# A change to a kernel

A Trainium2 kernel in Tile. Each change is traced through the code before it is run; then its result is given, and at the end why.

## The inputs

From the reference program:

~~~python
D_MODEL = 1024
BATCH = 1
SEQ = 1024
DEPTH = 2
ATTN_HEADS = 4
HEAD_DIM = 64
ATTN_W = ATTN_HEADS * 2 * HEAD_DIM
ROT_DIM = HEAD_DIM // 4
ROPE_THETA = 500000.0
Q_BLOCK = 128
CONV_W = 512
CONV_K = 31
D_FF = ((int(math.ceil(8 * D_MODEL / 3)) + 255) // 256) * 256
N_BRANCH = 2
Q_OFF = 0
K_OFF = Q_OFF + ATTN_W
V_OFF = K_OFF + ATTN_W
C_OFF = V_OFF + ATTN_W
G_OFF = C_OFF + 2 * CONV_W
N_IN = G_OFF + N_BRANCH * D_MODEL
N_MOD = 6
kernel_name = "gated_parallel_diffattn_conformer_hybrid"
_drawn_inputs = setup_inputs
def setup_inputs(seed: int = 0) -> dict:
    key = jax.random.key(seed)
    ks = jax.random.split(key, 24)
    f32 = jnp.float32
    def nrm(k, shape, s):
        return jax.random.normal(k, shape, f32) * s
    L = DEPTH
    return {
        "x": nrm(ks[0], (BATCH, SEQ, D_MODEL), 1.0),
        "c": nrm(ks[1], (BATCH, D_MODEL), 1.0),
        "positions": jnp.broadcast_to(jnp.arange(SEQ, dtype=jnp.int32)[None, :], (BATCH, SEQ)),
        "ada_w": nrm(ks[2], (L, D_MODEL, N_MOD * D_MODEL), 0.1 * D_MODEL ** -0.5),
        "ada_b": nrm(ks[3], (L, N_MOD * D_MODEL), 0.01),
        "norm1_g": 1.0 + nrm(ks[4], (L, D_MODEL), 0.01),
        "w_in": nrm(ks[5], (L, D_MODEL, N_IN), D_MODEL ** -0.5),
        "lambda_q1": nrm(ks[6], (L, HEAD_DIM), 0.1),
        "lambda_k1": nrm(ks[7], (L, HEAD_DIM), 0.1),
        "lambda_q2": nrm(ks[8], (L, HEAD_DIM), 0.1),
        "lambda_k2": nrm(ks[9], (L, HEAD_DIM), 0.1),
        "subln_g": 1.0 + nrm(ks[10], (L, 2 * HEAD_DIM), 0.01),
        "w_attn_o": nrm(ks[11], (L, ATTN_W, D_MODEL), ATTN_W ** -0.5),
        "dw_conv_w": nrm(ks[12], (L, CONV_K, 1, CONV_W), CONV_K ** -0.5),
        "dw_conv_b": nrm(ks[13], (L, CONV_W), 0.01),
        "conv_ln_g": 1.0 + nrm(ks[14], (L, CONV_W), 0.01),
        "conv_ln_b": nrm(ks[15], (L, CONV_W), 0.01),
        "w_conv_o": nrm(ks[16], (L, CONV_W, D_MODEL), CONV_W ** -0.5),
        "w_out": nrm(ks[17], (L, D_MODEL, D_MODEL), D_MODEL ** -0.5),
        "norm2_g": 1.0 + nrm(ks[18], (L, D_MODEL), 0.01),
        "w_ffn_in": nrm(ks[19], (L, D_MODEL, 2 * D_FF), D_MODEL ** -0.5),
        "w_ffn_out": nrm(ks[20], (L, D_FF, D_MODEL), D_FF ** -0.5),
        "final_g": 1.0 + nrm(ks[21], (D_MODEL,), 0.01),
    }
def setup_inputs(seed=0):
    import zlib
    import numpy as np
    out = dict(_drawn_inputs(seed))
    spreads = {}
    factors = {'norm1_g': 6.129,
     'lambda_q2': 5.18,
     'subln_g': 21.958,
     'dw_conv_b': 5.976,
     'conv_ln_g': 27.513,
     'conv_ln_b': 25.007,
     'norm2_g': 6.241,
     'final_g': 30.188}
    for name, (base, spread) in spreads.items():
        noise = np.random.default_rng([zlib.crc32(name.encode()), seed]).standard_normal(out[name].shape)
        drawn = base * np.exp(spread * noise) if base else spread * noise
        out[name] = __import__('jax').numpy.asarray(drawn.astype(out[name].dtype))
    for name, factor in factors.items():
        out[name] = (out[name] * factor).astype(out[name].dtype)
    return out
~~~

## The kernel

This version passes the check below. Parts that the changes do not touch are left out, as marked.

~~~python
import itertools
import math
from collections import deque
from contextlib import ExitStack
import numpy as np
import concourse.bass as bass
from concourse import mybir
F32 = mybir.dt.float32
F32R = mybir.dt.float32r
I32 = mybir.dt.int32
AF = mybir.ActivationFunctionType
ALU = mybir.AluOpType
AX = mybir.AxisListType
PSUM = bass.MemoryType.PSUM
DRAM = bass.MemoryType.DRAM
P = 128
D = 1024
T = 1024
L = 2
KT = D // P
HF = 512
HEADS = 4
D_FF = 2816
FT = D_FF // P
CONV_K = 31
AP_F = True
POOL_C = [(1, 1), (2, 1), (3, 1)]
GATES = [[0] * 8 + [3], [0] * 8 + [3], [0] * 8 + [4], [0] * 8 + [6]]
NCH = 4
CHUNKS = [3, 3, 3, 3, 3, 3, 2, 2]
VW = 48 + 16 + 1 + NCH * CONV_K + 12
VB_ADA, VB_G1, VB_G2, VB_SUB, VB_CW = 0, 48, 56, 64, 65
VB_CB = VB_CW + NCH * CONV_K
VB_LG = VB_CB + 4
VB_LB = VB_LG + 4
SWAP8 = [i ^ 8 for i in range(32)]
MAGIC = 12582912.0
# ... lines 38 to 51 left out
def trunk(tc, a):
    nc = tc.nc
    V, G, S, PE, DQ = nc.vector, nc.gpsimd, nc.scalar, nc.tensor, nc.sync
    top = ExitStack()
    def pool(name, bufs=1, side="left", **k):
        return tc.tile_pool(name=name, bufs=bufs, side=side, reuse_waits="tile", **k)
    cp = top.enter_context(pool("const"))
    sm = top.enter_context(pool("small"))
    wp = top.enter_context(pool("wstream"))
    hp = top.enter_context(pool("hbuf"))
    cvp = top.enter_context(pool("conv"))
    ntp = top.enter_context(pool("ntemp"))
    dr = top.enter_context(tc.tile_pool(name="scratch", bufs=1, space=DRAM))
    pm = top.enter_context(tc.tile_pool(name="pmain", bufs=2, space=PSUM))
    psc = top.enter_context(tc.tile_pool(name="pscore", bufs=2, space=PSUM))
    p1p = top.enter_context(tc.tile_pool(name="pone", bufs=2, space=PSUM))
    def p1(name, w=HF):
        return p1p.tile([P, w], F32, tag="p1", name=name)
    def nt(name, w=HF, dt=F32):
        return ntp.tile([P, w], dt, tag="nt", name=name, bufs=5)
    def pmt(name):
        return pm.tile([P, HF], F32, tag="pm", name=name)
    def psct(name):
        return psc.tile([P, T], F32, tag="sc", name=name, bufs=2)[:, 0:HF]
    def small(name, w, bufs=4, dt=F32):
        return sm.tile([P, w], dt, tag=name, name=name, bufs=bufs)
    xpool = ExitStack()
    xp = xpool.enter_context(pool("x", side="right"))
    xs = [xp.tile([P, T], F32, tag=f"x{j}", name=f"x{j}") for j in range(KT)]
    for j in range(KT):
        DQ.dma_start(xs[j], a["xT"][j])
    ident = cp.tile([P, P], F32, name="ident")
# ... lines 84 to 86 left out
    vec = cp.tile([P, L * VW + 8], F32, name="vec")
    DQ.dma_start(vec, a["vec"])
    invf = cp.tile([P, 1], F32, name="invf")
    DQ.dma_start(invf, a["invf"])
    pos_i = cp.tile([P, 64], I32, name="pos_i")
    DQ.dma_start(pos_i, a["pos"])
    ones = cp.tile([P, P], F32, name="ones")
    G.memset(ones, 1.0)
    nhalf = cp.tile([P, 8], F32, name="nhalf")
    G.memset(nhalf, -0.5)
    ident_r = cp.tile([P, P], F32R, name="ident_r")
    V.tensor_copy(ident_r, ident)
    negm_r = cp.tile([P, P], F32R, name="negm_r")
    V.tensor_copy(negm_r, negm)
    def vcol(l, base, j=0):
        o = l * VW + base + j
        return vec[:, o:o + 1]
    FG = L * VW
    def wslab(src, nk, pl=None):
        w = nk * P
        raw = wp.tile([P, w], F32, tag="wraw", name="wraw", bufs=2)
        DQ.dma_start(raw, src)
        wh, wl = ((pl or wp).tile([P, w], F32R, tag=n, name=n, bufs=2) for n in ("wh", "wl"))
        S.copy(wh, raw)
        G.tensor_tensor(wl, raw, wh.bitcast(F32), op=ALU.subtract)
        return wh, wl
    def linear_half(ps, w, rhs, nk, hf):
        wh, wl = w
        for k in range(nk):
            wc = slice(k * P, (k + 1) * P)
            PE.matmul(ps, wh[:, wc], rhs(0, k, hf), start=(k == 0), stop=False)
            PE.matmul(ps, wh[:, wc], rhs(1, k, hf), start=False, stop=False)
        for k in range(nk):
            wc = slice(k * P, (k + 1) * P)
            PE.matmul(ps, wl[:, wc], rhs(0, k, hf), start=False, stop=(k == nk - 1))
    bg = deque()
    def tick():
        if bg:
            bg.popleft()()
    def linear(w, rhs, nk, evac, name, hfs=(0, 1), pst=pmt):
        tick()
        for hf in hfs:
            ps = pst(name)
            linear_half(ps, w, rhs, nk, hf)
            evac(hf, slice(hf * HF, hf * HF + HF), ps)
    modb = [cp.tile([P, 48], F32, name=f"mod{l}") for l in range(L)]
    acol = [[cp.tile([P, 8], F32, name=f"acol{l}_{n}") for n in range(2)] for l in range(L)]
    gcol = [[cp.tile([P, 8], F32, name=f"gcol{l}_{n}") for n in range(2)] for l in range(L)]
    def silu_c(pl, bufs):
        cb = pl.tile([P, D], F32, tag="adraw", name="cb", bufs=bufs)
        cs = pl.tile([P, D], F32, name="cs", bufs=1)
        DQ.dma_start(cb, a["cb"])
        S.activation(cs, cb, AF.Sigmoid)
        V.tensor_tensor(cs, cs, cb, op=ALU.mult)
        return cs
    def ada_col(l, t, cs, pl, bufs, on_pool=False):
        raw = pl.tile([P, D], F32, tag="adraw", name="adraw", bufs=bufs)
        DQ.dma_start(raw, a["ada_w"][l, t])
        m = modb[l][:, t:t + 1]
        if on_pool:
            G.tensor_tensor(raw, raw, cs, op=ALU.mult)
            S.activation(raw, raw, AF.Copy, accum_out=m)
        else:
            V.scalar_tensor_tensor(raw, raw, 1.0, cs, op0=ALU.mult, op1=ALU.mult, accum_out=m)
        V.tensor_tensor(m, m, vcol(l, t), op=ALU.add)
        b, j = divmod(t, KT)
        if b % 3 == 1:
            n = b // 3
            V.scalar_tensor_tensor(acol[l][n][:, j:j + 1], m, 1.0, vcol(l, VB_G2 if n else VB_G1, j),
                                   op0=ALU.add, op1=ALU.mult)
        elif b % 3 == 2:
            V.tensor_scalar(gcol[l][b // 3][:, j:j + 1], m, 1.0, None, op0=ALU.add)
    Ct = cp.tile([P, T], F32, name="Ct")
    St = cp.tile([P, T], F32, name="St")
    def rope_tables():
        W = 64
        tmp = nt("ropetmp")
        ang, acc, sn, cs = (tmp[:, i * W:(i + 1) * W] for i in range(4))
        hl, t2 = tmp[:, 4 * W:6 * W], tmp[:, 6 * W:8 * W]
        t = t2[:, 0:W]
        ns = ang
        r2 = small("roper", 2 * W, 1)
        ahr = small("ahr", W, 1, F32R)
        V.tensor_copy(ang, pos_i)
        V.tensor_scalar(ang, ang, invf, None, op0=ALU.mult)
        V.tensor_copy(ahr, ang)
        V.tensor_copy(hl[:, 0:W], ahr.bitcast(F32))
        V.tensor_tensor(hl[:, W:], ang, hl[:, 0:W], op=ALU.subtract)
        def reduce1(x, r):
            G.tensor_scalar(r, x, MAGIC, None, op0=ALU.add)
            G.tensor_scalar(r, r, MAGIC, None, op0=ALU.subtract)
            G.tensor_tensor(x, x, r, op=ALU.subtract)
        r = r2[:, 0:W]
        first = True
        for c in reversed(INV2PI):
            G.tensor_scalar(t2, hl, c, None, op0=ALU.mult)
            reduce1(t2, r2)
            reduce1(t2, r2)
            for piece in (t2[:, W:], t2[:, 0:W]):
                if first:
                    G.tensor_copy(acc, piece)
                    first = False
                else:
                    G.tensor_tensor(acc, acc, piece, op=ALU.add)
                    reduce1(acc, r)
        S.activation(sn, acc, AF.Sin, scale=2.0 * math.pi)
        G.tensor_scalar(t, acc, 0.25, None, op0=ALU.add)
        reduce1(t, r)
        S.activation(cs, t, AF.Sin, scale=2.0 * math.pi)
        G.tensor_scalar(ns, sn, -1.0, None, op0=ALU.mult)
        d3 = dr.tile([3, P, W], F32, name="ropescr")
        for i, x in enumerate((cs, sn, ns)):
            DQ.dma_start(d3[i], x)
        G.memset(Ct, 1.0)
        G.memset(St, 0.0)
        def rows(i):
            return d3[i].rearrange("(f c) w -> f (c w)", f=8)
        for base in (0, 64):
            DQ.dma_start(Ct[base:base + 8, :], rows(0))
            DQ.dma_start(Ct[base + 8:base + 16, :], rows(0))
            DQ.dma_start(St[base:base + 8, :], rows(2))
            DQ.dma_start(St[base + 8:base + 16, :], rows(1))
    nlam = cp.tile([P, L], F32, name="nlam")
    subg = cp.tile([P, L], F32, name="subg")
    def lambdas():
        lv = nt("lv", 512)
        DQ.dma_start(lv, a["lamv"])
        pr = nt("pr", 256)
        lv4 = lv.rearrange("p (l q d) -> p l q d", l=L, q=4)
        d = cp.tile([P, 4], F32, name="lamd")
        for l in range(L):
            li = 0.8 - 0.6 * math.exp(-0.3 * l)
            for n in range(2):
                i = l * 2 + n
                V.tensor_tensor(pr[:, i * 64:i * 64 + 64], lv4[:, l, 2 * n, :],
                                lv4[:, l, 2 * n + 1, :], op=ALU.mult)
                V.reduce_sum(d[:, i:i + 1], pr[:, i * 64:i * 64 + 64], axis=AX.X)
            V.tensor_scalar(subg[:, l:l + 1], vcol(l, VB_SUB), 1.0 - li, None, op0=ALU.mult)
        S.activation(d, d, AF.Exp)
        for l in range(L):
            li = 0.8 - 0.6 * math.exp(-0.3 * l)
            V.tensor_tensor(nlam[:, l:l + 1], d[:, 2 * l + 1:2 * l + 2], d[:, 2 * l:2 * l + 1],
                            op=ALU.subtract)
            V.tensor_scalar(nlam[:, l:l + 1], nlam[:, l:l + 1], li, None, op0=ALU.subtract)
    def sum_sq(Sq, xs, hf, j, E=None):
        hs = slice(hf * HF, hf * HF + HF)
        if j == 0:
            S.activation(Sq, xs[j][:, hs], AF.Square)
        else:
            t = nt("sqt")
            S.activation(t, xs[j][:, hs], AF.Square)
            (E or V).tensor_tensor(Sq, Sq, t, op=ALU.add)
    def rstd_diag(Sq, inv_n, eps, pst, nq, dg):
        for q in range(nq):
            PE.matmul(pst[:, q:q + 1], Sq[:, q * P:(q + 1) * P], ones[:, 0:1], start=True, stop=True)
        ms = small("ms", 4)[:, 0:nq]
        V.tensor_scalar(ms, pst[:, 0:nq], inv_n, eps, op0=ALU.mult, op1=ALU.add)
        G.tensor_tensor(ms, ms, nhalf[:, 0:nq], op=ALU.pow)
        for q in range(nq):
            V.tensor_scalar(dg[:, q * P:(q + 1) * P], ident, ms[:, q:q + 1], None, op0=ALU.mult)
        return dg
    def rstd_spread(dg, pb, nq):
        for q in range(nq):
            PE.matmul(pb[:, q * P:(q + 1) * P], ones, dg[:, q * P:(q + 1) * P], start=True, stop=True)
        return pb
    def rstd_bcast(Sq, inv_n, eps, name):
        return rstd_spread(rstd_diag(Sq, inv_n, eps, p1("pst"), 4, nt("dg")), p1(name), 4)
    def hparts(name):
        return [hp.tile([P, KT, HF], F32R, tag="H", name=f"{name}{p}", bufs=4) for p in "hl"]
    def norm_half(xs, hf, pb, ac, bc, name, on_pool=False):
        hh, hl = hparts(name)
        hs = slice(hf * HF, hf * HF + HF)
        for j in range(KT):
            t = nt("ntt")
            V.scalar_tensor_tensor(t, xs[j][:, hs], ac[:, j:j + 1], pb, op0=ALU.mult, op1=ALU.mult)
            if on_pool:
                S.activation(t, t, AF.Identity, bias=bc[:, j:j + 1])
                S.copy(hh[:, j, :], t)
                G.tensor_tensor(hl[:, j, :], t, hh[:, j, :].bitcast(F32), op=ALU.subtract)
            else:
                S.activation(hh[:, j, :], t, AF.Identity, bias=bc[:, j:j + 1])
                V.scalar_tensor_tensor(hl[:, j, :], t, bc[:, j:j + 1], hh[:, j, :].bitcast(F32),
                                       op0=ALU.add, op1=ALU.subtract)
        return hh, hl
    def project_head(l, hd, A, hrhs):
        qs, ks = {}, {}
        def rotate(hs, ps):
            t1 = A.tile([P, HF], F32, tag="rt", name="t1", bufs=4)
            t2 = A.tile([P, HF], F32, tag="rt", name="t2", bufs=4)
            V.stream_shuffle(t1, ps, SWAP8)
            V.tensor_tensor(t2, ps, Ct[:, hs], op=ALU.mult)
            G.tensor_tensor(t1, t1, St[:, hs], op=ALU.mult)
            G.tensor_tensor(t2, t2, t1, op=ALU.add)
            return t2
        def evac_k(hf, hs, ps):
            t2 = rotate(hs, ps)
            for c in range(2):
                src = t2[c * 64:c * 64 + 64, :]
                st = A.tile([P, HF], F32R, tag="ks", name="kst", bufs=8)
                hi = st[c * 64:c * 64 + 64, :]
                S.copy(hi, src)
                V.tensor_tensor(st[(1 - c) * 64:(1 - c) * 64 + 64, :], src, hi.bitcast(F32),
                                op=ALU.subtract)
                ks[(c, hf)] = st
        def evac_q(hf, hs, ps):
            t2 = rotate(hs, ps)
            for c in range(2):
                src = t2[c * 64:c * 64 + 64, :]
                th = A.tile([P, HF], F32R, tag="qs", name="qsh", bufs=12)
                tl = A.tile([P, HF], F32R, tag="qs", name="qsl", bufs=12)
                for r in range(2):
                    S.copy(th[r * 64:r * 64 + 64, :], src)
                for r in range(2):
                    V.tensor_tensor(tl[r * 64:r * 64 + 64, :], src,
                                    th[c * 64:c * 64 + 64, :].bitcast(F32), op=ALU.subtract)
                qs[(c, 0, hf)] = th
                qs[(c, 1, hf)] = tl
        vs = A.tile([P, KT, 2, P], F32R, tag="vs", name="vs", bufs=1)
        def evac_v(hf, hs, ps):
            vf = A.tile([P, HF], F32, tag="rt", name="vf", bufs=4)
            S.copy(vf, ps)
            pt = p1("pvt")
            for q in range(4):
                PE.transpose(pt[:, q * P:(q + 1) * P], vf[:, q * P:(q + 1) * P], ident)
            pt3 = pt.rearrange("p (t d) -> p t d", d=P)
            hi, lo = (vs[:, hf * 4:hf * 4 + 4, i, :] for i in range(2))
            S.copy(hi, pt3)
            V.tensor_tensor(lo, pt3, hi.bitcast(F32), op=ALU.subtract)
        linear(wslab(a["w_in"][l, 4 + hd], KT), hrhs, KT, evac_k, "pk")
        linear(wslab(a["w_in"][l, hd], KT), hrhs, KT, evac_q, "pq")
        linear(wslab(a["w_in"][l, 8 + hd], KT), hrhs, KT, evac_v, "pv")
        return qs, ks, vs
    def attend_head(l, A, qkv, oT, filler):
        qs, ks, vs = qkv
        for hf in range(2):
            pot = None
            o4 = A.tile([P, HF], F32, tag="o4", name="o4", bufs=1)
            for ii in range(4):
                i = hf * 4 + ii
                filler(i)
                n = (i + 1) * P
                qc = slice(ii * P, ii * P + P)
                es = []
                sx = small("sx", 2)
                for c in range(2):
                    ps = psc.tile([P, T], F32, tag="sc", name="psc", bufs=2)
                    for n0 in range(0, n, HF):
                        n1 = min(n, n0 + HF)
                        last = n1 == n
                        PE.matmul(ps[:, n0:n1], qs[(c, 0, hf)][:, qc], ks[(c, n0 // HF)][:, 0:n1 - n0],
                                  start=True, stop=False)
                        PE.matmul(ps[:, n0:n1], qs[(c, 1, hf)][:, qc], ks[(c, n0 // HF)][:, 0:n1 - n0],
                                  start=False, stop=not last)
                    PE.matmul(ps[:, n - P:n], ident_r, negm_r, start=False, stop=True)
                    mx = small("mx", 1)
                    V.reduce_max(mx, ps[:, 0:n], axis=AX.X)
                    nb = small("nb", 1)
                    V.tensor_scalar(nb, mx, -0.125, None, op0=ALU.mult)
                    e = A.tile([P, T], F32, tag="e", name="e", bufs=3)
                    S.activation(e[:, 0:n], ps[:, 0:n], AF.Exp, bias=nb, scale=0.125,
                                 accum_out=sx[:, c:c + 1])
                    es.append(e)
                r = small("r", 2)
                V.reciprocal(r, sx)
                f = small("f", 1)
                V.tensor_scalar(f, sx[:, 0:1], r[:, 1:2], nlam[:, l:l + 1], op0=ALU.mult, op1=ALU.mult)
                at = es[0]
                V.scalar_tensor_tensor(at[:, 0:n], es[1][:, 0:n], f, at[:, 0:n],
                                       op0=ALU.mult, op1=ALU.add)
                po = p1("po", 2 * P)
                for n0 in range(0, n, HF):
# ... lines 358 to 361 left out
                    ath = A.tile([P, HF], F32R, tag="ath", name="ath", bufs=2)
                    atl = A.tile([P, HF], F32R, tag="atl", name="atl", bufs=2)
# ... lines 364 to 384 left out
    xd = dr.tile([KT, P, T], F32, name="xd")
    ud = dr.tile([NCH, P, T], F32, name="ud")
    cd = dr.tile([NCH, P, T], F32, name="cd")
    zd = dr.tile([NCH, P, T], F32, name="zd")
    gd = dr.tile([2 * KT, P, T], F32, name="gd")
    def glu_pool():
        st = ExitStack()
        return st, st.enter_context(pool("glu"))
    def glu_slab(l, i, pl):
        return wslab(a["w_in"][l, (16, 12)[i % 2] + i // 2], KT, pl if i >= 2 else None)
    ust, up = glu_pool()
    ap0 = ust.enter_context(pool("ada0"))
    cs0 = silu_c(ap0, 7)
    Sqs = [nt("Sq") for hf in range(2)]
    for j in range(KT):
        for hf in range(2):
# ... lines 401 to 403 left out
            else:
                t = ap0.tile([P, HF], F32, tag="ht", name="sqt", bufs=4)
# ... lines 406 to 413 left out
    ws = []
    for j in range(KT):
# ... lines 416 to 419 left out
        for hf in range(2):
            hs = slice(hf * HF, hf * HF + HF)
            hh, hl = hs_parts[hf]
            xj = xs[j][:, hs]
            (G if hf else V).tensor_tensor(xj, xj, pbs[hf], op=ALU.mult)
            t = ap0.tile([P, HF], F32, tag="ht", name="ht", bufs=4)
            S.activation(t, xj, AF.Identity, bias=modb[0][:, j:j + 1], scale=acol[0][0][:, j:j + 1])
            S.copy(hh[:, j, :], t)
            V.tensor_tensor(hl[:, j, :], t, hh[:, j, :].bitcast(F32), op=ALU.subtract)
    rope_tables()
    lambdas()
    for l in range(L):
        xpool.close()
        xsrc = a["xT"] if l == 0 else xd
        def hrhs(part, k, hf, hh=hs_parts):
            return hh[hf][part][:, k, :]
        def glu(c, evs=None):
            sgs = {}
            def evac_gb(hf, hs, ps):
                sgs[hf] = up.tile([P, HF], F32, tag="sg", name="sg", bufs=3)
                S.activation(sgs[hf], ps, AF.Sigmoid)
            def evac_ga(hf, hs, ps):
                V.tensor_tensor(sgs[hf], ps, sgs[hf], op=ALU.mult)
                DQ.dma_start(ud[c][:, hs], sgs[hf])
            if evs:
                return evac_gb, evac_ga
            linear(wslab(a["w_in"][l, 16 + c], KT), hrhs, KT, evac_gb, "pgb")
            linear(wslab(a["w_in"][l, 12 + c], KT), hrhs, KT, evac_ga, "pga", pst=psct)
        if l > 0:
            ust, up = glu_pool()
            ws = [glu_slab(l, i, up) for i in range(4)]
        evs = [glu(c, True) for c in range(2)]
        pas = [psc.tile([P, T], F32, tag="sc", name="pga", bufs=2) for c in range(2)]
        for hf in range(2):
            hs = slice(hf * HF, hf * HF + HF)
            for i in range(4):
                c = i // 2
                ps = pas[c][:, hs] if i % 2 else (p1 if c else pmt)("pgb")
                linear_half(ps, ws[i], hrhs, KT, hf)
                evs[c][i % 2](hf, hs, ps)
        for c in range(2, NCH):
            glu(c)
        if l == 0:
            for t in range(16, 48):
                ada_col(0, t, cs0, ap0, 7)
        ust.close()
        osk = ExitStack()
        op = osk.enter_context(pool("oT", side="right"))
        ast = ExitStack()
        A = ast.enter_context(pool("attn"))
        def conv(c):
            E = V
            for hf in range(2):
                uc = cvp.tile([P, 2 * HF + CONV_K - 1], F32, tag="cv", name="uc", bufs=2)
                u, acc = uc[:, 0:HF + CONV_K - 1], uc[:, HF + CONV_K - 1:]
                if hf == 0:
                    G.memset(u[:, 0:CONV_K - 1], 0.0)
                    DQ.dma_start(u[:, CONV_K - 1:], ud[c][:, 0:HF])
                else:
                    DQ.dma_start(u, ud[c][:, HF - CONV_K + 1:T])
                for k in range(CONV_K):
                    w = vcol(l, VB_CW, c * CONV_K + k)
                    if (c, hf) in POOL_C:
                        if k == 0:
                            S.activation(acc, u[:, 0:HF], AF.Identity, bias=vcol(l, VB_CB, c), scale=w)
                        else:
                            t = A.tile([P, HF], F32, tag="ct", name="ct", bufs=1)
                            S.activation(t, u[:, k:k + HF], AF.Copy, scale=w)
                            G.tensor_tensor(acc, acc, t, op=ALU.add)
                    elif k == 0:
                        E.tensor_scalar(acc, u[:, 0:HF], w, vcol(l, VB_CB, c), op0=ALU.mult, op1=ALU.add)
                    else:
                        E.scalar_tensor_tensor(acc, u[:, k:k + HF], w, acc, op0=ALU.mult, op1=ALU.add)
                DQ.dma_start(cd[c][:, hf * HF:hf * HF + HF], acc)
        def conv_norm_steps():
            W = 2 * P
            st = {}
            def cn(name):
                return cvp.tile([P, W], F32, tag="cn", name=name, bufs=4)
            def s1(t):
                d4 = cvp.tile([P, NCH, W], F32, tag="cv", name="d4", bufs=2)
                DQ.dma_start(d4, cd[:, :, t * W:(t + 1) * W].rearrange("c p t -> p c t"))
                csum = cn("csum")
                V.tensor_tensor(csum, d4[:, 0, :], d4[:, 1, :], op=ALU.add)
                V.tensor_tensor(csum, csum, d4[:, 2, :], op=ALU.add)
                V.tensor_tensor(csum, csum, d4[:, 3, :], op=ALU.add)
                st[t] = [d4, csum]
            def s2(t):
                d4, csum = st[t]
                pmu = pmt("pmu")[:, 0:W]
                PE.matmul(pmu, ones, csum, start=True, stop=True)
                vsum = csum
                for c in range(NCH):
                    d = d4[:, c, :]
                    V.scalar_tensor_tensor(d, pmu, -1.0 / 512.0, d, op0=ALU.mult, op1=ALU.add)
                    if c == 0:
                        S.activation(vsum, d, AF.Square)
                    else:
                        sqd = cn("sqd")
                        S.activation(sqd, d, AF.Square)
                        G.tensor_tensor(vsum, vsum, sqd, op=ALU.add)
            def s3(t):
                st[t].append(rstd_diag(st[t][1], 1.0 / 512.0, 1e-5, pmt("pst"), 2, cn("dgc")))
            def s4(t):
                d4, _, dg = st.pop(t)
                pb = rstd_spread(dg, pmt("prl")[:, 0:W], 2)
                for c in range(NCH):
                    d = d4[:, c, :]
                    V.scalar_tensor_tensor(d, d, vcol(l, VB_LG, c), pb, op0=ALU.mult, op1=ALU.mult)
                    G.tensor_scalar(d, d, vcol(l, VB_LB, c), None, op0=ALU.add)
                DQ.dma_start(zd[:, :, t * W:(t + 1) * W].rearrange("c p t -> p c t"), d4)
            for t0 in (0, 2):
                for f in (s1, s2, s3, s4):
                    bg.append(lambda f=f, t0=t0: (f(t0), f(t0 + 1)))
        oT = [op.tile([P, T], F32, tag=f"oT{hd}", name=f"oT{hd}", bufs=1) for hd in range(HEADS)]
        gate_i = iter(range(2 * KT))
        def gates(n):
            for g in itertools.islice(gate_i, n):
                def evac_g(hf, hs, ps):
                    sg = nt("graw")
                    S.copy(sg, ps)
                    DQ.dma_start(gd[g][:, hs], sg)
                linear(wslab(a["w_in"][l, 20 + g], KT), hrhs, KT, evac_g, "pg")
        qkv = project_head(l, 0, A, hrhs)
        for hd in range(HEADS):
            if hd == 2:
                for c in range(NCH):
                    conv(c)
            if hd == 3:
                conv_norm_steps()
            attend_head(l, A, qkv, oT[hd], lambda i: gates(GATES[hd][i]))
            gates(GATES[hd][HEADS * 2])
            if hd + 1 < HEADS:
                qkv = project_head(l, hd + 1, A, hrhs)
        ast.close()
        bst = ExitStack()
        O = bst.enter_context(pool("opart"))
        oparts = [O.tile([P, HEADS, T], F32R, tag="O", name=f"o{p}", bufs=2) for p in "hl"]
        for hd in range(HEADS):
            S.copy(oparts[0][:, hd, :], oT[hd])
            V.tensor_tensor(oparts[1][:, hd, :], oT[hd], oparts[0][:, hd, :].bitcast(F32), op=ALU.subtract)
# ... lines 561 to 563 left out
        B = bst.enter_context(pool("branch"))
        def gin(g):
            sg = B.tile([P, T], F32, tag="zg", name="gin", bufs=6)
            DQ.dma_start(sg, gd[g])
            S.activation(sg, sg, AF.Sigmoid)
            return sg
        early = {g: gin(g) for g in range(2)}
        uparts = [B.tile([P, NCH, T], F32R, tag=f"u{p}", name=f"u{p}", bufs=1) for p in "hl"]
        for c in range(NCH):
            z = B.tile([P, T], F32, tag="zg", name="z", bufs=6)
            DQ.dma_start(z, zd[c])
            for hf in range(2):
# ... lines 576 to 580 left out
                V.tensor_tensor(uparts[1][:, c, hs], sg, uparts[0][:, c, hs].bitcast(F32),
                                op=ALU.subtract)
        def orhs(part, k, hf, oo=oparts):
            return oo[part][:, k, hf * HF:hf * HF + HF]
        def urhs(part, k, hf, uu=uparts):
            return uu[part][:, k, hf * HF:hf * HF + HF]
        mparts = [hparts("m0"), hparts("m1")]
        def branch(j, g, w, rhs):
            sg = early.pop(g) if g in early else gin(g)
            def evac(hf, hs, ps):
                V.tensor_tensor(sg[:, hs], ps, sg[:, hs], op=ALU.mult)
            linear(wslab(a[w][l, j], HEADS), rhs, HEADS, evac, "py", (0, 1), psct if j % 2 else pmt)
            return sg
        ta = {}
        for j in range(KT + 1):
            if j < KT:
                ta[j] = branch(j, j, "w_attn_o", orhs)
            if j > 0:
                tc_ = branch(j - 1, KT + j - 1, "w_conv_o", urhs)
                ta_ = ta.pop(j - 1)
                G.tensor_tensor(ta_, ta_, tc_, op=ALU.add)
                for hf in range(2):
                    hs = slice(hf * HF, hf * HF + HF)
                    S.copy(mparts[hf][0][:, j - 1, :], ta_[:, hs])
                    V.tensor_tensor(mparts[hf][1][:, j - 1, :], ta_[:, hs],
                                    mparts[hf][0][:, j - 1, :].bitcast(F32), op=ALU.subtract)
        def mrhs(part, k, hf, mm=mparts):
            return mm[hf][part][:, k, :]
        bst.close()
        xpool = ExitStack()
        xp = xpool.enter_context(pool(f"x{l}", side="right"))
        xs = [xp.tile([P, T], F32, tag=f"x{j}", name=f"x{j}") for j in range(KT)]
        for j in range(KT):
            DQ.dma_start(xs[j], xsrc[j])
        h2 = [None, None]
        for hf in range(2):
            hs = slice(hf * HF, hf * HF + HF)
            Sq = nt("Sq")
            for j in range(KT):
                ps = psct("pwo")
                linear_half(ps, wslab(a["w_out"][l, j], KT), mrhs, KT, hf)
                V.scalar_tensor_tensor(xs[j][:, hs], ps, gcol[l][0][:, j:j + 1], xs[j][:, hs],
                                       op0=ALU.mult, op1=ALU.add)
                sum_sq(Sq, xs, hf, j)
            pb = rstd_bcast(Sq, 1.0 / D, 1e-6, "prn")
            h2[hf] = norm_half(xs, hf, pb, acol[l][1], modb[l][:, 24:32], "g")
        def h2rhs(part, k, hf, hh=h2):
            return hh[hf][part][:, k, :]
        fst = ExitStack()
        F = fst.enter_context(pool("ffn"))
        if l + 1 < L:
            cs1 = silu_c(F, 1)
        g2 = gcol[l][1]
        gp = {}
        def ffn_in(f, hfs=(0, 1)):
            if f not in gp:
                gp[f] = [F.tile([P, T], F32R, tag="g" + p, name="g" + p, bufs=6) for p in "hl"]
            gh, gl = gp[f]
            tick()
            wg = wslab(a["w_ffn_in"][l, f], KT)
            wu = wslab(a["w_ffn_in"][l, FT + f], KT)
            sgs = {}
            def gate(hf):
                ps = pmt("pfg")
                linear_half(ps, wg, h2rhs, KT, hf)
                sgs[hf] = F.tile([P, HF], F32, tag="fs", name="fsg", bufs=3)
                S.activation(sgs[hf], ps, AF.Sigmoid)
                V.tensor_tensor(sgs[hf], ps, sgs[hf], op=ALU.mult)
            def up(hf):
                ps = pmt("pfu")
                linear_half(ps, wu, h2rhs, KT, hf)
                hs = slice(hf * HF, hf * HF + HF)
                V.tensor_tensor(sgs[hf], ps, sgs[hf], op=ALU.mult)
                S.copy(gh[:, hs], sgs[hf])
                G.tensor_tensor(gl[:, hs], sgs[hf], gh[:, hs].bitcast(F32), op=ALU.subtract)
            for fn in (gate, up):
                tick()
                for hf in hfs:
                    fn(hf)
        def ffn_out(f0, nf, j, hfs):
            w = wslab(a["w_ffn_out"][l, j, :, f0 * P:(f0 + nf) * P], nf)
            def grhs(part, k, hf):
                return gp[f0 + k][part][:, hf * HF:hf * HF + HF]
            for hf in hfs:
                hs = slice(hf * HF, hf * HF + HF)
                ps = psct("pfo")
                linear_half(ps, w, grhs, nf, hf)
                V.scalar_tensor_tensor(xs[j][:, hs], ps, g2[:, j:j + 1], xs[j][:, hs],
                                       op0=ALU.mult, op1=ALU.add)
        for hf in range(2):
            for f in range(2):
                ffn_in(f, (hf,))
        f0 = 0
        for ci, nf in enumerate(CHUNKS[:-1]):
            for f in range(max(f0 + (1 if ci else 0), 2), f0 + nf + 1):
                ffn_in(f)
                if l + 1 < L:
                    for t in range(max(3 * f - 12, 0), min(3 * f - 9, 48)):
                        ada_col(l + 1, t, cs1, F, 1, AP_F)
            for j in range(KT if ci < len(CHUNKS) - 2 else KT // 2):
                ffn_out(f0, nf, j, (0, 1))
            f0 += nf
        nf = CHUNKS[-1]
        np_ = CHUNKS[-2]
        for hf in range(2):
            hs = slice(hf * HF, hf * HF + HF)
            ffn_in(f0 + 1, (hf,))
            for j in range(KT // 2, KT):
                ffn_out(f0 - np_, np_, j, (hf,))
            Sq = nt("Sq")
            for j in range(KT):
                ffn_out(f0, nf, j, (hf,))
                sum_sq(Sq, xs, hf, j)
                if l + 1 < L:
                    DQ.dma_start(xd[j][:, hs], xs[j][:, hs])
            pb = rstd_bcast(Sq, 1.0 / D, 1e-6, "prn")
            if l + 1 < L:
                hs_parts[hf] = norm_half(xs, hf, pb, acol[l + 1][0], modb[l + 1][:, 0:8], "h")
            else:
                for j in range(KT):
                    y = nt("y")
                    V.scalar_tensor_tensor(y, xs[j][:, hs], vec[:, FG + j:FG + j + 1], pb,
                                           op0=ALU.mult, op1=ALU.mult)
# ... lines 704 to 709 left out
    def slabs(w):
        l, k, n = w.shape
        return w.reshape(l, k // P, P, n // P, P).transpose(0, 3, 2, 1, 4).reshape(l, n // P, P, k)
    def cols(v):
        return v.reshape(-1, P).T
# ... lines 715 to 738 left out
def kernel(**inputs):
# ... lines 740 to 744 left out
    for name, v in _layout(inputs).items():
        arrays[f"in_{name}_dram"] = v
        aps[name] = nc.dram_tensor(f"in_{name}_dram", v.shape, mybir.dt.from_np(v.dtype),
                                   kind="ExternalInput").ap()
    aps["out"] = nc.dram_tensor("out_0_dram", (KT, P, T), F32, kind="ExternalOutput").ap()
# ... lines 750 to 755 left out
~~~

## The check

Each version is built for the chip and then run in the instruction-level simulator with its race detector on. The run must end, and the outputs must be finite and agree with the reference within bounds. A version can fail by a data race, a semaphore race, a deadlock, NaN or inf, wrong values, a read of memory that it has not written, or a refusal by the build. The simulator fills memory that was never written with NaN and refuses most reads of bytes that still belong to an earlier tile. Tile gives a tile its slot at its first write; tiles of one tag take their slots in the order in which the code first writes them, while other ready work may be reordered; a deadlock over slots is found when the kernel is built.

## Change 1, to the kernel above

~~~diff
--- before.py
+++ after.py
@@ -23,9 +23,10 @@
 D_FF = 2816
 FT = D_FF // P
 CONV_K = 31
-AP_F = True
-POOL_C = [(1, 1), (2, 1), (3, 1)]
-GATES = [[0] * 8 + [3], [0] * 8 + [3], [0] * 8 + [4], [0] * 8 + [6]]
+FSB, ADB, AP_F = 2, 2, True
+CONV = ((0, 0, 0), (0, 1, 1), (1, 0, 0), (2, 0, 0), (3, 0, 0), (1, 1, 1), (2, 1, 0), (3, 1, 0))
+SCB = 3
+PLAN = "P0 A0 g3 P1 A1 g3 P2 C A2 g1 n g1 n g1 n P3 n A3 g1 n g1 n g1 n g4 n"
 NCH = 4
 CHUNKS = [3, 3, 3, 3, 3, 3, 2, 2]
 VW = 48 + 16 + 1 + NCH * CONV_K + 12
@@ -63,16 +64,16 @@
     ntp = top.enter_context(pool("ntemp"))
     dr = top.enter_context(tc.tile_pool(name="scratch", bufs=1, space=DRAM))
     pm = top.enter_context(tc.tile_pool(name="pmain", bufs=2, space=PSUM))
-    psc = top.enter_context(tc.tile_pool(name="pscore", bufs=2, space=PSUM))
-    p1p = top.enter_context(tc.tile_pool(name="pone", bufs=2, space=PSUM))
+    psc = top.enter_context(tc.tile_pool(name="pscore", bufs=SCB, space=PSUM))
+    p1p = top.enter_context(tc.tile_pool(name="pone", bufs=8 - 2 - SCB, space=PSUM))
     def p1(name, w=HF):
         return p1p.tile([P, w], F32, tag="p1", name=name)
     def nt(name, w=HF, dt=F32):
-        return ntp.tile([P, w], dt, tag="nt", name=name, bufs=5)
+        return ntp.tile([P, w], dt, tag="nt", name=name, bufs=4)
     def pmt(name):
         return pm.tile([P, HF], F32, tag="pm", name=name)
     def psct(name):
-        return psc.tile([P, T], F32, tag="sc", name=name, bufs=2)[:, 0:HF]
+        return psc.tile([P, HF], F32, tag="sc", name=name, bufs=SCB)
     def small(name, w, bufs=4, dt=F32):
         return sm.tile([P, w], dt, tag=name, name=name, bufs=bufs)
     xpool = ExitStack()
@@ -102,16 +103,19 @@
         o = l * VW + base + j
         return vec[:, o:o + 1]
     FG = L * VW
-    def wslab(src, nk, pl=None):
-        w = nk * P
+    def wslab(src, nk, pl=None, nj=1):
+        w = nk * nj * P
         raw = wp.tile([P, w], F32, tag="wraw", name="wraw", bufs=2)
-        DQ.dma_start(raw, src)
+        if nj > 1:
+            DQ.dma_start(raw.rearrange("p (j k) -> p j k", j=nj), src.rearrange("j p k -> p j k"))
+        else:
+            DQ.dma_start(raw, src)
         wh, wl = ((pl or wp).tile([P, w], F32R, tag=n, name=n, bufs=2) for n in ("wh", "wl"))
         S.copy(wh, raw)
         G.tensor_tensor(wl, raw, wh.bitcast(F32), op=ALU.subtract)
         return wh, wl
-    def linear_half(ps, w, rhs, nk, hf):
-        wh, wl = w
+    def linear_half(ps, w, rhs, nk, hf, j=0):
+        wh, wl = (x[:, j * nk * P:(j + 1) * nk * P] for x in w)
         for k in range(nk):
             wc = slice(k * P, (k + 1) * P)
             PE.matmul(ps, wh[:, wc], rhs(0, k, hf), start=(k == 0), stop=False)
@@ -124,7 +128,6 @@
         if bg:
             bg.popleft()()
     def linear(w, rhs, nk, evac, name, hfs=(0, 1), pst=pmt):
-        tick()
         for hf in hfs:
             ps = pst(name)
             linear_half(ps, w, rhs, nk, hf)
@@ -316,36 +319,42 @@
         linear(wslab(a["w_in"][l, hd], KT), hrhs, KT, evac_q, "pq")
         linear(wslab(a["w_in"][l, 8 + hd], KT), hrhs, KT, evac_v, "pv")
         return qs, ks, vs
-    def attend_head(l, A, qkv, oT, filler):
+    def attend_head(l, A, qkv, oT):
         qs, ks, vs = qkv
         for hf in range(2):
             pot = None
             o4 = A.tile([P, HF], F32, tag="o4", name="o4", bufs=1)
             for ii in range(4):
                 i = hf * 4 + ii
-                filler(i)
                 n = (i + 1) * P
                 qc = slice(ii * P, ii * P + P)
                 es = []
-                sx = small("sx", 2)
+                chunks = [(n0, min(n, n0 + HF)) for n0 in range(0, n, HF)]
+                nk = len(chunks)
+                sx = small("sx", 4)[:, 0:2 * nk]
                 for c in range(2):
-                    ps = psc.tile([P, T], F32, tag="sc", name="psc", bufs=2)
-                    for n0 in range(0, n, HF):
-                        n1 = min(n, n0 + HF)
+                    pss = []
+                    mx = small("mx", 2)
+                    for b, (n0, n1) in enumerate(chunks):
                         last = n1 == n
-                        PE.matmul(ps[:, n0:n1], qs[(c, 0, hf)][:, qc], ks[(c, n0 // HF)][:, 0:n1 - n0],
-                                  start=True, stop=False)
-                        PE.matmul(ps[:, n0:n1], qs[(c, 1, hf)][:, qc], ks[(c, n0 // HF)][:, 0:n1 - n0],
-                                  start=False, stop=not last)
-                    PE.matmul(ps[:, n - P:n], ident_r, negm_r, start=False, stop=True)
-                    mx = small("mx", 1)
-                    V.reduce_max(mx, ps[:, 0:n], axis=AX.X)
+                        ps = psct("psc")
+                        pss.append(ps)
+                        ksb = ks[(c, b)][:, 0:n1 - n0]
+                        PE.matmul(ps[:, 0:n1 - n0], qs[(c, 0, hf)][:, qc], ksb, start=True, stop=False)
+                        PE.matmul(ps[:, 0:n1 - n0], qs[(c, 1, hf)][:, qc], ksb, start=False, stop=not last)
+                        if last:
+                            PE.matmul(ps[:, n1 - n0 - P:n1 - n0], ident_r, negm_r, start=False, stop=True)
+                        V.reduce_max(mx[:, b:b + 1], ps[:, 0:n1 - n0], axis=AX.X)
                     nb = small("nb", 1)
-                    V.tensor_scalar(nb, mx, -0.125, None, op0=ALU.mult)
+                    V.tensor_scalar(nb, mx[:, 0:1], mx[:, nk - 1:nk], -0.125, op0=ALU.max, op1=ALU.mult)
                     e = A.tile([P, T], F32, tag="e", name="e", bufs=3)
-                    S.activation(e[:, 0:n], ps[:, 0:n], AF.Exp, bias=nb, scale=0.125,
-                                 accum_out=sx[:, c:c + 1])
+                    for b, (n0, n1) in enumerate(chunks):
+                        S.activation(e[:, n0:n1], pss[b][:, 0:n1 - n0], AF.Exp, bias=nb, scale=0.125,
+                                     accum_out=sx[:, 2 * b + c:2 * b + c + 1])
                     es.append(e)
+                if nk > 1:
+                    V.tensor_tensor(sx[:, 0:2], sx[:, 0:2], sx[:, 2:4], op=ALU.add)
+                sx = sx[:, 0:2]
                 r = small("r", 2)
                 V.reciprocal(r, sx)
                 f = small("f", 1)
@@ -449,12 +458,11 @@
             ust, up = glu_pool()
             ws = [glu_slab(l, i, up) for i in range(4)]
         evs = [glu(c, True) for c in range(2)]
-        pas = [psc.tile([P, T], F32, tag="sc", name="pga", bufs=2) for c in range(2)]
         for hf in range(2):
             hs = slice(hf * HF, hf * HF + HF)
             for i in range(4):
                 c = i // 2
-                ps = pas[c][:, hs] if i % 2 else (p1 if c else pmt)("pgb")
+                ps = (pmt, psct, p1, p1 if hf else psct)[i]("pg")
                 linear_half(ps, ws[i], hrhs, KT, hf)
                 evs[c][i % 2](hf, hs, ps)
         for c in range(2, NCH):
@@ -467,9 +475,9 @@
         op = osk.enter_context(pool("oT", side="right"))
         ast = ExitStack()
         A = ast.enter_context(pool("attn"))
-        def conv(c):
+        def conv(work):
             E = V
-            for hf in range(2):
+            for c, hf, on_pool in work:
                 uc = cvp.tile([P, 2 * HF + CONV_K - 1], F32, tag="cv", name="uc", bufs=2)
                 u, acc = uc[:, 0:HF + CONV_K - 1], uc[:, HF + CONV_K - 1:]
                 if hf == 0:
@@ -479,7 +487,7 @@
                     DQ.dma_start(u, ud[c][:, HF - CONV_K + 1:T])
                 for k in range(CONV_K):
                     w = vcol(l, VB_CW, c * CONV_K + k)
-                    if (c, hf) in POOL_C:
+                    if on_pool:
                         if k == 0:
                             S.activation(acc, u[:, 0:HF], AF.Identity, bias=vcol(l, VB_CB, c), scale=w)
                         else:
@@ -495,7 +503,7 @@
             W = 2 * P
             st = {}
             def cn(name):
-                return cvp.tile([P, W], F32, tag="cn", name=name, bufs=4)
+                return cvp.tile([P, W], F32, tag="cn", name=name, bufs=2)
             def s1(t):
                 d4 = cvp.tile([P, NCH, W], F32, tag="cv", name="d4", bufs=2)
                 DQ.dma_start(d4, cd[:, :, t * W:(t + 1) * W].rearrange("c p t -> p c t"))
@@ -540,17 +548,19 @@
                     S.copy(sg, ps)
                     DQ.dma_start(gd[g][:, hs], sg)
                 linear(wslab(a["w_in"][l, 20 + g], KT), hrhs, KT, evac_g, "pg")
-        qkv = project_head(l, 0, A, hrhs)
-        for hd in range(HEADS):
-            if hd == 2:
-                for c in range(NCH):
-                    conv(c)
-            if hd == 3:
+        qkv = {}
+        for op_, n in ((t[0], int(t[1:] or 0)) for t in PLAN.split()):
+            if op_ == "P":
+                qkv[n] = project_head(l, n, A, hrhs)
+            elif op_ == "A":
+                attend_head(l, A, qkv.pop(n), oT[n])
+            elif op_ == "g":
+                gates(n)
+            elif op_ == "C":
+                conv(CONV)
                 conv_norm_steps()
-            attend_head(l, A, qkv, oT[hd], lambda i: gates(GATES[hd][i]))
-            gates(GATES[hd][HEADS * 2])
-            if hd + 1 < HEADS:
-                qkv = project_head(l, hd + 1, A, hrhs)
+            elif op_ == "n":
+                tick()
         ast.close()
         bst = ExitStack()
         O = bst.enter_context(pool("opart"))
@@ -585,33 +595,38 @@
         def urhs(part, k, hf, uu=uparts):
             return uu[part][:, k, hf * HF:hf * HF + HF]
         mparts = [hparts("m0"), hparts("m1")]
-        def branch(j, g, w, rhs):
-            sg = early.pop(g) if g in early else gin(g)
-            def evac(hf, hs, ps):
-                V.tensor_tensor(sg[:, hs], ps, sg[:, hs], op=ALU.mult)
-            linear(wslab(a[w][l, j], HEADS), rhs, HEADS, evac, "py", (0, 1), psct if j % 2 else pmt)
-            return sg
-        ta = {}
-        for j in range(KT + 1):
-            if j < KT:
-                ta[j] = branch(j, j, "w_attn_o", orhs)
-            if j > 0:
-                tc_ = branch(j - 1, KT + j - 1, "w_conv_o", urhs)
-                ta_ = ta.pop(j - 1)
-                G.tensor_tensor(ta_, ta_, tc_, op=ALU.add)
+        PYB = itertools.cycle((pmt, psct, psct, p1))
+        def branch(j0, g0, w, rhs):
+            ws = wslab(a[w][l, j0:j0 + 2], HEADS, nj=2)
+            out = []
+            for jj in range(2):
+                g = g0 + j0 + jj
+                sg = early.pop(g) if g in early else gin(g)
                 for hf in range(2):
                     hs = slice(hf * HF, hf * HF + HF)
-                    S.copy(mparts[hf][0][:, j - 1, :], ta_[:, hs])
-                    V.tensor_tensor(mparts[hf][1][:, j - 1, :], ta_[:, hs],
-                                    mparts[hf][0][:, j - 1, :].bitcast(F32), op=ALU.subtract)
+                    ps = next(PYB)("py")
+                    linear_half(ps, ws, rhs, HEADS, hf, jj)
+                    V.tensor_tensor(sg[:, hs], ps, sg[:, hs], op=ALU.mult)
+                out.append(sg)
+            return out
+        ta = {}
+        for j0 in range(0, KT + 2, 2):
+            if j0 < KT:
+                ta[j0] = branch(j0, 0, "w_attn_o", orhs)
+            if j0 > 0:
+                for j, ta_, tc_ in zip((j0 - 2, j0 - 1), ta.pop(j0 - 2), branch(j0 - 2, KT, "w_conv_o", urhs)):
+                    G.tensor_tensor(ta_, ta_, tc_, op=ALU.add)
+                    for hf in range(2):
+                        hs = slice(hf * HF, hf * HF + HF)
+                        S.copy(mparts[hf][0][:, j, :], ta_[:, hs])
+                        V.tensor_tensor(mparts[hf][1][:, j, :], ta_[:, hs],
+                                        mparts[hf][0][:, j, :].bitcast(F32), op=ALU.subtract)
         def mrhs(part, k, hf, mm=mparts):
             return mm[hf][part][:, k, :]
         bst.close()
         xpool = ExitStack()
         xp = xpool.enter_context(pool(f"x{l}", side="right"))
         xs = [xp.tile([P, T], F32, tag=f"x{j}", name=f"x{j}") for j in range(KT)]
-        for j in range(KT):
-            DQ.dma_start(xs[j], xsrc[j])
         h2 = [None, None]
         for hf in range(2):
             hs = slice(hf * HF, hf * HF + HF)
@@ -619,6 +634,8 @@
             for j in range(KT):
                 ps = psct("pwo")
                 linear_half(ps, wslab(a["w_out"][l, j], KT), mrhs, KT, hf)
+                if hf == 0:
+                    DQ.dma_start(xs[j], xsrc[j])
                 V.scalar_tensor_tensor(xs[j][:, hs], ps, gcol[l][0][:, j:j + 1], xs[j][:, hs],
                                        op0=ALU.mult, op1=ALU.add)
                 sum_sq(Sq, xs, hf, j)
@@ -629,7 +646,7 @@
         fst = ExitStack()
         F = fst.enter_context(pool("ffn"))
         if l + 1 < L:
-            cs1 = silu_c(F, 1)
+            cs1 = silu_c(F, ADB)
         g2 = gcol[l][1]
         gp = {}
         def ffn_in(f, hfs=(0, 1)):
@@ -643,11 +660,11 @@
             def gate(hf):
                 ps = pmt("pfg")
                 linear_half(ps, wg, h2rhs, KT, hf)
-                sgs[hf] = F.tile([P, HF], F32, tag="fs", name="fsg", bufs=3)
+                sgs[hf] = F.tile([P, HF], F32, tag="fs", name="fsg", bufs=FSB)
                 S.activation(sgs[hf], ps, AF.Sigmoid)
                 V.tensor_tensor(sgs[hf], ps, sgs[hf], op=ALU.mult)
             def up(hf):
-                ps = pmt("pfu")
+                ps = p1("pfu")
                 linear_half(ps, wu, h2rhs, KT, hf)
                 hs = slice(hf * HF, hf * HF + HF)
                 V.tensor_tensor(sgs[hf], ps, sgs[hf], op=ALU.mult)
@@ -657,16 +674,19 @@
                 tick()
                 for hf in hfs:
                     fn(hf)
-        def ffn_out(f0, nf, j, hfs):
-            w = wslab(a["w_ffn_out"][l, j, :, f0 * P:(f0 + nf) * P], nf)
+        def ffn_out(f0, nf, j0, hfs, post=None):
+            w = wslab(a["w_ffn_out"][l, j0:j0 + 2, :, f0 * P:(f0 + nf) * P], nf, nj=2)
             def grhs(part, k, hf):
                 return gp[f0 + k][part][:, hf * HF:hf * HF + HF]
-            for hf in hfs:
-                hs = slice(hf * HF, hf * HF + HF)
-                ps = psct("pfo")
-                linear_half(ps, w, grhs, nf, hf)
-                V.scalar_tensor_tensor(xs[j][:, hs], ps, g2[:, j:j + 1], xs[j][:, hs],
-                                       op0=ALU.mult, op1=ALU.add)
+            for j in (j0, j0 + 1):
+                for hf in hfs:
+                    hs = slice(hf * HF, hf * HF + HF)
+                    ps = psct("pfo")
+                    linear_half(ps, w, grhs, nf, hf, j - j0)
+                    V.scalar_tensor_tensor(xs[j][:, hs], ps, g2[:, j:j + 1], xs[j][:, hs],
+                                           op0=ALU.mult, op1=ALU.add)
+                    if post:
+                        post(hf, j)
         for hf in range(2):
             for f in range(2):
                 ffn_in(f, (hf,))
@@ -676,8 +696,8 @@
                 ffn_in(f)
                 if l + 1 < L:
                     for t in range(max(3 * f - 12, 0), min(3 * f - 9, 48)):
-                        ada_col(l + 1, t, cs1, F, 1, AP_F)
-            for j in range(KT if ci < len(CHUNKS) - 2 else KT // 2):
+                        ada_col(l + 1, t, cs1, F, ADB, AP_F)
+            for j in range(0, KT if ci < len(CHUNKS) - 2 else KT // 2, 2):
                 ffn_out(f0, nf, j, (0, 1))
             f0 += nf
         nf = CHUNKS[-1]
@@ -685,14 +705,15 @@
         for hf in range(2):
             hs = slice(hf * HF, hf * HF + HF)
             ffn_in(f0 + 1, (hf,))
-            for j in range(KT // 2, KT):
+            for j in range(KT // 2, KT, 2):
                 ffn_out(f0 - np_, np_, j, (hf,))
             Sq = nt("Sq")
-            for j in range(KT):
-                ffn_out(f0, nf, j, (hf,))
+            def post(hf, j, Sq=Sq, hs=hs):
                 sum_sq(Sq, xs, hf, j)
                 if l + 1 < L:
                     DQ.dma_start(xd[j][:, hs], xs[j][:, hs])
+            for j in range(0, KT, 2):
+                ffn_out(f0, nf, j, (hf,), post)
             pb = rstd_bcast(Sq, 1.0 / D, 1e-6, "prn")
             if l + 1 < L:
                 hs_parts[hf] = norm_half(xs, hf, pb, acol[l + 1][0], modb[l + 1][:, 0:8], "h")
~~~

### Trace

1. The hunks, in order.
- Constants: `AP_F`, `POOL_C`, `GATES` give way to `FSB, ADB, AP_F = 2, 2, True`, `CONV`, `SCB = 3`, `PLAN`.
- PSUM pools: tag "sc" goes from 2 tiles of [P, T] to 3 of [P, HF]; tag "p1" goes from 2 to 3 buffers. SBUF: tag "nt" goes from 5 to 4.
- `wslab`/`linear_half`: two output columns per slab, index `j*nk*P`.
- `linear`: loses `tick()`.
- `attend_head`: scores in chunks of one bank, `sx` width 4, `mx` width 2.
- GLU start: new choice of PSUM tags.
- `conv(work)`: order from `CONV`; the flag `on_pool` comes from the tuple.
- `conv_norm_steps`: tag "cn" goes from 4 buffers to 2.
- Head loop: driven by `PLAN`.
- `branch`: pairs of columns, PSUM tags cycled by `PYB`.
- `xs[j]` load: moved into the `w_out` loop.
- FFN: "adraw" 1 to 2, "fs" 3 to 2, `up` uses `p1`, `ffn_out` takes pairs and a `post`.

2. PSUM banks. Tag "pm" has 2 tiles of 2 KiB, "sc" has 3, and "p1" has `8 - 2 - SCB` = 3. The sum is 8 banks. Before it was 2 + 2*2 + 2 = 8. Each matmul output is at most 512 fp32 wide, which is the one-bank limit the Trainium skill gives. This fits.

3. SBUF. "nt" drops 2 KiB and "cn" drops 2*1 KiB. In the FFN, "adraw" adds 4 KiB and "fs" drops 2 KiB, so the FFN phase is 2 KiB smaller than before. Slab width is 4*2*128 = 1024 in `branch` and at most 3*2*128 = 768 in `ffn_out`, no larger than the 1024 already used. `sx` and `mx` grow by a few bytes. No growth remains to overflow.

4. Slab indexing. `src` in `branch` is `a[w][l, j0:j0+2]`, shape [2, P, 512]; `raw.rearrange("p (j k) -> p j k", j=2)` is [P, 2, 512]. The partition is dim 0 on the SBUF side. `linear_half(..., j=1)` takes columns 512:1024. For `ffn_out` with nf=3 the source is [2, P, 384], and j=1 takes 384:768; with nf=2 it takes 256:512. These agree.

5. Attention chunks. For i=0, n=128, there is one chunk (0, 128). `mx[:, 0:1]` and `mx[:, nk-1:nk]` are both column 0, which is written. `sx` columns 0 and 1 are written by c=0 and c=1. For i=4, n=640, chunks are (0, 512) and (512, 640): the last has width 128 and the mask lands at 0:128. For i=7 the last chunk is 512 wide and the mask lands at 384:512. `sx` columns are 0, 1 for b=0 and 2, 3 for b=1, and `sx[:, 0:2] += sx[:, 2:4]` joins them. The first chunk is closed by `stop=not last`, the last by the mask matmul. The maximum times -0.125 equals the old bias.

6. Can three "sc" slots starve there? For i=4 the tiles are c0b0, c0b1, c1b0, c1b1. The fourth needs c0b0, whose last reader is the Exp of c=0; that needs only `mx`, `nb`, an "sx" slot and an "e" slot. "e" has 3 slots and a row uses 2. No cycle.

7. `PLAN`. Gate counts are 3+3+1+1+1+1+1+1+4 = 16 = 2*KT. The `n` entries are 3 + 1 + 3 + 1 = 8. `conv_norm_steps` appends 2*4 = 8 closures, all after `C`. So every step is written before `ast.close()` and `zd` is complete before the `z` tiles are loaded from it. Heads 0 to 3 each have a P before their A. "qs" needs 8 of 12 slots per head, and P3 is written after A2.

8. "cn" slots. The tag has `bufs=2`. The closures are `(f(t0), f(t0 + 1))`, so the first `n` runs `s1(0)` and `s1(1)`. Each does `csum = cn("csum")` and `V.tensor_tensor(csum, d4[:, 0, :], d4[:, 1, :], op=ALU.add)`. After these first writes both slots are taken: csum(0), csum(1).

9. The second `n` runs `s2(0)`. It sets `vsum = csum`, so csum(0) stays in use. At c=0, `S.activation(vsum, d, AF.Square)` writes it. At c=1, `sqd = cn("sqd")` and `S.activation(sqd, d, AF.Square)` make the third first write under the tag. Question: which slot can be free?

10. csum(0) is free only after its last accessor. Later accessors are `G.tensor_tensor(vsum, vsum, sqd, op=ALU.add)` for c=1, 2, 3, and the matmuls in `rstd_diag(st[t][1], ...)` of `s3(0)`. The first of these reads the very `sqd` that waits for a slot, so csum(0) cannot be released first.

11. csum(1) is free only after `s2(1)` and `s3(1)`. `s2(1)` needs its own three `sqd` tiles, whose first writes follow those of `s2(0)` in tag order; and its adds into csum(1) read them. So csum(1) cannot be released first either. With four slots, the two csum tiles left two for the sqd tiles and then for `dgc`; with two, nothing is left. Reordering other ready work does not help, because each blocked item depends on the missing slot. This is a closed cycle, found when the kernel is built.

12. Tag "nt" at 4. `rstd_bcast` holds Sq and dg; `sum_sq` holds Sq and t, `norm_half` holds only t. `lambdas` holds lv and pr. The prologue has two Sq tiles, with lines 401 to 403 and 406 to 413 left out. Printed uses stay within 4.

13. "zg" at 6. ta[0] holds 2, then ta[2] takes 2, then `branch(0, KT, ...)` takes 2: six in all. The next pair waits for releases by adds and copies that are already supplied. Each middle trip frees 4 of them. This is full but not cyclic.

14. `xs[j]` load. At hf=0 the DMA precedes the first read of xs[j] and fills all T columns; hf=1 reads the second half after it. `post(hf, j)` runs after the update of the same half, so Sq and `xd` see final values. "fs" at 2 holds both halves' gates, released by `up`. "adraw" at 2 holds one `cb`, then rotates.

15. GLU. For hf=0 the tags are pm, sc, p1, sc; for hf=1 pm, sc, p1, p1. Each tile is read by its evac at once. "sg" uses one slot per pair. No cycle.

16. Weighing. One fault stands: the cycle over tag "cn" in `s2(0)`, certain in every schedule and met at build, before any value is computed. PSUM, SBUF, slab indexing and the chunked softmax close without a fault. The forecast is that the build stops on a slot deadlock.

Verdict before the run: it deadlocks (chance of passing: 3 in 100).

### Result

The version deadlocked.

~~~text
DeadlockException: Deadlock detected!
Tile d4_5270 (needed by I-5271, InstDMACopy from kernel.py::509) is waiting for a slot of tag 'cv' of pool 'conv' (bufs=2); all of that tag's slots are held by d4_4245, d4_4251.
Tile sqd_4324 (needed by I-4325, InstActivation from kernel.py::527) is waiting for a slot of tag 'cn' of pool 'conv' (bufs=2); all of that tag's slots are held by csum_4247, csum_4253.
Tile wh_4606 (needed by I-4608, InstTensorCopy from kernel.py::114) is waiting for a slot of tag 'wh' (without tag= or offset=, a tile's tag is its name) of pool 'wstream' (bufs=2); all of that tag's slots are held by wh_4434, wh_4514.
Tile wraw_5282 (needed by I-5283, InstDMACopy from kernel.py::112) is waiting for a slot of tag 'wraw' (without tag= or offset=, a tile's tag is its name) of pool 'wstream' (bufs=2); all of that tag's slots are held by wraw_4604, wraw_5208.
If the tiles on a line above must be live at the same time, raise bufs= for their tag or give some of them another tag.
  line 771, in kernel: with _tile.TileContext(nc, schedule_with_timeline_sim=True) as tc:
~~~

## Trying a fix

Steps 8 to 11 found this fault: `sqd_4324` waits for tag 'cn' (bufs=2), held by `csum_4247` and `csum_4253`. A third slot supplies the rotating `sqd`, then `dgc`; the 'cv', 'wh' and 'wraw' lines follow from it.

~~~diff
--- before.py
+++ after.py
@@ -504,5 +504,5 @@
             st = {}
             def cn(name):
-                return cvp.tile([P, W], F32, tag="cn", name=name, bufs=2)
+                return cvp.tile([P, W], F32, tag="cn", name=name, bufs=3)
             def s1(t):
                 d4 = cvp.tile([P, NCH, W], F32, tag="cv", name="d4", bufs=2)
~~~

Each `sqd` frees the third slot after its add. `dgc` of the first tile then takes it, and `dgc` of the second takes the first `csum` slot after its matmuls. The next pair of sums follows `csum` and `dgc` releases. The slot costs 1 KiB per partition; with "nt" down 2 KiB and "cn" still down 1 KiB, the FFN phase stays 1 KiB under the old kernel. The left-out lines that may use "nt" or "p1" are the remaining risk. Chance of passing: 88 in 100.

The patched version passed the check.

The patched version passed, so three "cn" slots break the cycle and the "cv", "wh" and "wraw" waits go with it; it was not run on a chip. The patch cures the fault for the check and adds no order. It gives up half of the tag's saving, 1 of 2 KiB. The forecast's doubt about the left-out lines did not come true. No hunk was tested alone.

## Why change 1 failed

Tiles of one tag get slots in the order of their first writes, and a slot is freed only after the last use of its tile. A tag therefore needs enough slots for the next tile and for the tiles whose last use cannot come before its first write: here two sums and one temporary. The order of the first writes comes from the check's text, and the message shows both slots still held by the sums. Before the change `bufs=4` protected the same lines, with one slot to spare.

On a chip. The build stops while the instructions are being ordered, so no program exists and nothing reaches a chip.

The trace in hindsight. No doubt was left open about the build: steps 8 to 11 decided the case and hold.

Recounted, the 8 banks of step 2, the 16 gates and 8 `n` entries of step 7 and the 6 "zg" slots of step 13 hold too. The message also lists "cv", "wh" and "wraw", which the trace did not foresee as stuck.

The first run stopped at the build, so it did not settle the points closed in steps 4, 6, 13, 14 and 15. The patched version keeps those parts of the change and passed, so they hold under the check. Step 12 rests partly on left-out prologue lines; the pass supports it. The trace named no second fault, and none showed.

To carry over. When a change lowers `bufs` of a tag shared by differently named tiles, count those whose last use cannot come before the next one's first write, and add that next one. Where a loop runs a step for two indices before the following step, as `(f(t0), f(t0 + 1))` does, count both indices' tiles plus the temporary.
